# A change to a kernel

A Trainium2 kernel in Tile for eight cores. Each change is traced through the code before it is run; then its result is given, and at the end why.

## The inputs

From the reference program:

~~~python
D_MODEL = 1024
BATCH = 1
SEQ = 1024
DEPTH = 1
HEAD_DIM = 64
NSA_HEADS = 8
NSA_KV_HEADS = 2
SWA_HEADS = 8
SWA_KV_HEADS = 2
CMP_BLOCK = 32
CMP_STRIDE = 16
CMP_HIDDEN = 256
SLC_BLOCK = 64
N_SELECT = 16
NSA_WINDOW = 512
SWA_WINDOW = 128
Q_BLOCK = 128
RMS_EPS = 1e-6
NEG = -1e30
BIG = 1e30
NSA_WIDTH = NSA_HEADS * HEAD_DIM
SWA_WIDTH = SWA_HEADS * HEAD_DIM
KV_NSA = NSA_KV_HEADS * HEAD_DIM
KV_SWA = SWA_KV_HEADS * HEAD_DIM
SPLIT_SIZES = (NSA_WIDTH, 2 * KV_NSA, 2 * KV_NSA, 2 * KV_NSA, 3 * NSA_HEADS, NSA_WIDTH,
               SWA_WIDTH, 2 * KV_SWA, SWA_WIDTH, 2 * D_MODEL)
D_IN = sum(SPLIT_SIZES)
kernel_name = 'hybrid_nsa_swa_sink_gated_block'
_drawn_inputs = setup_float32
def setup_float32(seed: int = 0) -> dict:
    key = jax.random.key(0)
    ks = jax.random.split(key, 20)
    D, L, dh = D_MODEL, DEPTH, HEAD_DIM
    nrm = lambda k, shape, fan: jax.random.normal(k, shape, jnp.float32) * (fan ** -0.5)
    return {
        'x': jax.random.normal(ks[0], (BATCH, SEQ, D), jnp.float32),
        'c': jax.random.normal(ks[1], (BATCH, D), jnp.float32),
        'w_ada': nrm(ks[2], (L, D, 3 * D), D) * 0.5,
        'b_ada': 0.01 * jax.random.normal(ks[3], (L, 3 * D), jnp.float32),
        'g_pre': 1.0 + 0.05 * jax.random.normal(ks[4], (L, D), jnp.float32),
        'g_post': 1.0 + 0.05 * jax.random.normal(ks[5], (L, D), jnp.float32),
        'w_in': nrm(ks[6], (L, D, D_IN), D),
        'pe_cmp_k': 0.02 * jax.random.normal(ks[7], (L, CMP_BLOCK, dh), jnp.float32),
        'pe_cmp_v': 0.02 * jax.random.normal(ks[8], (L, CMP_BLOCK, dh), jnp.float32),
        'w_cmp_k1': nrm(ks[9], (L, CMP_BLOCK * dh, CMP_HIDDEN), CMP_BLOCK * dh),
        'w_cmp_k2': nrm(ks[10], (L, CMP_HIDDEN, dh), CMP_HIDDEN),
        'w_cmp_v1': nrm(ks[11], (L, CMP_BLOCK * dh, CMP_HIDDEN), CMP_BLOCK * dh),
        'w_cmp_v2': nrm(ks[12], (L, CMP_HIDDEN, dh), CMP_HIDDEN),
        'w_o_nsa': nrm(ks[13], (L, NSA_WIDTH, D), NSA_WIDTH),
        'w_o_swa': nrm(ks[14], (L, SWA_WIDTH, D), SWA_WIDTH),
        'w_out': nrm(ks[15], (L, D, D), D),
        'sinks': jax.random.normal(ks[16], (L, SWA_HEADS), jnp.float32),
    }
def setup_float32(seed=0):
    import zlib
    import numpy as np
    out = dict(_drawn_inputs(seed))
    spreads = {}
    factors = {'b_ada': 4.259, 'pe_cmp_k': 64.0, 'pe_cmp_v': 8.0}
    for name, (base, spread) in spreads.items():
        noise = np.random.default_rng([zlib.crc32(name.encode()), seed]).standard_normal(out[name].shape)
        drawn = base * np.exp(spread * noise) if base else spread * noise
        out[name] = __import__('jax').numpy.asarray(drawn.astype(out[name].dtype))
    for name, factor in factors.items():
        out[name] = (out[name] * factor).astype(out[name].dtype)
    return out
def setup_inputs():
    return {k: jnp.asarray(v).astype(jnp.bfloat16) for k, v in setup_float32(0).items()}
~~~

## The kernel

This version passes the check below. Parts that the changes do not touch are left out, as marked.

~~~python
import functools
import ml_dtypes
import numpy as np
import concourse.bass as bass
from concourse import mybir
from concourse.kernels.custom_comms.operand import DstId
from concourse.libnrt import get_dma_mask_from_physical, logical_to_physical_core_id
BF = mybir.dt.bfloat16
F32 = mybir.dt.float32
ACT = mybir.ActivationFunctionType
ALU = mybir.AluOpType
AX = mybir.AxisListType
N = 8
S = 1024
D = 1024
P = 128
# ... lines 17 to 19 left out
EPS = 1e-6
KA = 100
SINK = 64
# ... lines 23 to 29 left out
def _const_tables():
    i = np.arange(P)
    ident = np.eye(P)
# ... lines 33 to 45 left out
def _aug_tables():
# ... lines 47 to 49 left out
    for h in range(8):
        sl = 2.0 ** (-(h + 1))
# ... lines 52 to 71 left out
def _chip(arm):
    r = arm.logical % N
    base = arm.logical - r
    return r, [_phys(arm.node_id_4, base + t) for t in range(N)], int(arm) % 128
def _masks(me, cores, per):
    order = sorted(range(len(cores)), key=lambda t: bin(get_dma_mask_from_physical(me, cores[t])).count("1"))
    taken, out = 0, [0] * len(cores)
    for t in order:
        free = get_dma_mask_from_physical(me, cores[t]) & ~taken
        mine = [e for e in range(16) if free >> e & 1][:per]
        assert len(mine) == per
        out[t] = sum(1 << e for e in mine)
        taken |= out[t]
    return out
def kernel(tc, ins, outs):
    nc = tc.nc
    out = outs[0]
    w_in = ins["w_in"]
# ... lines 90 to 93 left out
    ET = mybir.EngineType
    with tc.sbuf_pool(name="sb", bufs=1) as sb, tc.sbuf_pool(name="wk", bufs=2) as wk, tc.psum_pool(
        name="ps", bufs=6
    ) as psA, tc.psum_pool(name="pso", bufs=2) as psO:
        def T(name, shape, dt=BF):
            return sb.tile(shape, dt, name=name)
        def bank():
            return psA.tile([P, 512], F32, name="bank", tag="bank")
        def tileO():
            return psO.tile([P, 512], F32, name="op", tag="op")
        xn_mine = T("xn_mine", [P, 4, 8, P])
# ... lines 105 to 107 left out
        gate_mine = T("gate_mine", [P, 1], F32)
        gate_all = T("gate_all", [P, 8, 1], F32)
        kraw = T("kraw", [P, S])
        ka = {b: T("ka_" + b, [P, S]) for b in ("s", "w", "b")}
        va = {b: T("va_" + b, [P, 8, 65]) for b in ("s", "w", "b")}
        gi_mine = T("gi_mine", [P, 8, 4], F32)
# ... lines 114 to 130 stand in the diff
            def transfer(arm, phys, mask, sem, pieces):
                to = DstId(rid=arm.pa.rid, pnc=phys % N)
                return bass.RemoteDMATransfer(
                    dma_engine_mask=mask,
                    pieces=[
                        ([src], [bass.Dst(dst, rid=to.rid, pnc=to.pnc, write_sem=sem.sem)]) for src, dst in pieces
                    ],
                )
            def exchange(build, local=None):
                for arm in tc.SwitchCoreId([ET.Pool], n=512):
                    r, cores, me = _chip(arm)
                    tr = build(arm, r, cores, me)
                    if tr:
                        cc.remote_dma_fused(tr, local_sem=local)
            x_h = T("x_h", [P, 4, D])
            xv = ins["x"][0].rearrange("(t p) d -> p t d", p=P)
# ... lines 147 to 150 left out
            nc.vector.memset(epsd[:, 0:1], EPS * D)
            nc.vector.memset(epsd[:, 1:2], EPS)
            warm = T("warm", [P, 1], F32)
            c1 = T("c1", list(c1_np.shape))
            w_ada = T("w_ada", [P, 8, 384])
            wav = ins["w_ada"][0].rearrange("(k p) c -> p k c", p=P)
            nc.sync.dma_start(out=x_h[:, 0:1, :], in_=xv[:, 0:1, :])
            nc.scalar.dma_start(out=c1[:, 0:384], in_=c1_d[:, 0:384])
            nc.scalar.dma_start(out=cT[:], in_=ins["c"][0].rearrange("(k p) -> p k", p=P))
            nc.scalar.activation(out=warm[:], in_=epsd[:, 0:1], func=ACT.Sqrt)
            nc.sync.dma_start(out=x_h[:, 1:2, :], in_=xv[:, 1:2, :])
            nc.sync.dma_start(out=x_h[:, 2:4, :], in_=xv[:, 2:4, :])
            pid = nc.sync.partition_id()
            nc.sync.dma_start(out=w_ada[:, :, 0:256], in_=wav[:, :, bass.ds(pid * 256, 256)])
            nc.sync.dma_start(out=bT[:, 0:2], in_=ins["b_ada"][0, bass.ds(pid * 256, 256)].rearrange("(j p) -> p j", p=P))
            ident = c1[:, 0:128]
# ... lines 167 to 185 left out
            kc = T("kc", [P, P])
# ... lines 187 to 197 left out
            def norm(i):
                xt = x_h[:, i, :]
                ss = wk.tile([P, 1], F32, name="ss", bufs=4)
                if i % 2 == 0:
                    junk = wk.tile([P, D], BF, name="junk", bufs=1)
# ... lines 203 to 213 left out
                for h in range(2):
                    tp = bank()
                    for k in range(4):
                        kk = 4 * h + k
                        nc.tensor.matmul(tp[:, k * P : (k + 1) * P], lhsT=x_h[:, i, kk * P : (kk + 1) * P], rhs=dg[:], start=True, stop=True)
                    dst = xn_mine[:, i, 4 * h : 4 * h + 4, :].rearrange("p k r -> p (k r)")
# ... lines 220 to 223 left out
                def send_xn(arm, r, cores, me):
                    pair = [cores[r], cores[r ^ 1]]
                    m = _masks(me, pair, 8)
                    src = xn_mine[:, i].rearrange("p k s -> p (k s)")
                    dst = xn_all[:, (r % 2) * 4 + i].rearrange("p k s -> p (k s)")
# ... lines 229 to 233 left out
            for _ in range(10):
# ... lines 235 to 237 left out
            mps = bank()
# ... lines 239 to 243 left out
            nc.vector.tensor_tensor(out=mod_mine[:], in0=mps[:, 0:2], in1=bT[:, 0:2], op=ALU.add)
            def send_mod(arm, r, cores, me):
                m = _masks(me, cores, 2)
                return [transfer(arm, cores[t], m[t], e1, [(mod_mine[:], mod_all[:, r, :])]) for t in range(N)]
            exchange(send_mod, loc)
            norm(2)
            norm(3)
            idle = bank()
            for _ in range(5):
                nc.tensor.matmul(idle[:], lhsT=ident, rhs=x_h[:, 0, 0:512], start=True, stop=True)
            nc.scalar.activation(out=warm[:], in_=xn_mine[:, 3, 7, 0:1], func=ACT.Tanh)
            nc.vector.tensor_copy(out=w_sb[:, 0, 128:130], in_=xn_mine[:, 3, 3, 126:128])
            nc.scalar.copy(out=w_sb[:, 0, 130:132], in_=xn_mine[:, 3, 7, 126:128])
            wload(128, 64, pid * 64)
            wload(192, 64, pid * 64 + 1816)
# ... lines 259 to 261 left out
            nc.sync.dma_start(out=pe[:, 0:64], in_=ins["pe_cmp_k"][0])
            nc.sync.dma_start(out=pe[:, 64:128], in_=ins["pe_cmp_v"][0])
            w1 = T("w1", [P, 32, 64])
            for kv, name in enumerate(("w_cmp_k1", "w_cmp_v1")):
                nc.sync.dma_start(
                    out=w1[64 * kv : 64 * kv + 64], in_=ins[name][0].rearrange("(t d) c -> d t c", t=32)
                )
            cc.wait_inc(e1, 16, acquire=[mod_all[:]])
            mod = mod_all[:].rearrange("p r j -> p (r j)")
            amul = T("amul", [P, 8], F32)
# ... lines 272 to 281 stand in the diff
                    op1=ALU.add,
                )
            shf = T("shf", [P, 8])
            nc.vector.tensor_copy(out=shf[:], in_=mod[:, 0:8])
            for k in range(8):
                nc.vector.tensor_scalar(
                    out=ws[:, k, 0:128], in0=w_sb[:, k, 0:128], scalar1=amul[:, k : k + 1], scalar2=None, op0=ALU.mult
                )
            pid_v = nc.vector.partition_id()
            bps = tileO()
            bc = T("bc", [P, 8], F32)
            def bias(j):
# ... lines 294 to 297 left out
            bias(0)
            idle = bank()
            for _ in range(5):
                nc.tensor.matmul(idle[:], lhsT=ident, rhs=x_h[:, 0, 0:512], start=True, stop=True)
# ... lines 302 to 304 left out
            cc.wait_inc(e0, 64, acquire=[xn_all[:]])
            def proj(j, h, between=None):
                ps = bank()
                for k in range(8):
                    if k == 4 and between:
                        between()
                    nc.tensor.matmul(
                        ps[:], lhsT=ws[:, k, j * P : (j + 1) * P], rhs=xn_all[:, 4 * h : 4 * h + 4, k, :], start=k == 0, stop=k == 7
                    )
                return ps
            kvT = T("kvT", [P, S])
            def values_of(h):
                vps = psO.tile([P, 4, 64], BF, name="vps", tag="op")
# ... lines 318 to 320 left out
                def send_kv(arm, r, cores, me):
# ... lines 322 to 325 left out
                    if b == 0:
                        pieces = [(kvT[:, hs], kraw[:, hs])]
                    else:
                        n = "swb"[b - 1]
                        vs = slice(4 * h, 4 * h + 4)
                        pieces = [
# ... lines 332 to 336 left out
            def kv_out(h, ps):
                m = h * 512 + (256 if h else 512)
                nc.vector.tensor_scalar(
                    out=kvT[:, h * 512 : m], in0=ps[:, 0 : m - h * 512], scalar1=bc[:, 0:1], scalar2=None, op0=ALU.add
                )
                if h:
                    nc.scalar.activation(out=kvT[:, m : m + 256], in_=ps[:, 256:512], func=ACT.Identity, bias=bc[:, 0:1])
            kv_out(0, proj(0, 0))
            kv_out(1, proj(0, 1, lambda: values_of(0)))
            bias(1)
            nc.vector.tensor_scalar(out=bc[:, 3:4], in0=bps[:, 1:2], scalar1=0.125, scalar2=None, op0=ALU.mult)
            peT = T("peT", [P, 32])
            hps = bank()
            hb = T("hb", [P, 2], F32)
            def hidden(col, n, rhs):
                for t in range(32):
                    for kv in range(2):
                        pr = slice(64 * kv, 64 * kv + 64)
                        nc.tensor.matmul(hps[pr, col : col + n], lhsT=w1[pr, t, :], rhs=rhs(pr, t), start=t == 0, stop=t == 31)
            def positions():
                pps = psO.tile([P, 32], BF, name="pps", tag="op")
                nc.tensor.transpose(pps[:], pe[:], c1[0:32, 0:32])
                nc.vector.tensor_copy(out=peT[:], in_=pps[:])
                hidden(64, 1, lambda pr, t: peT[pr, t : t + 1])
                nc.vector.tensor_copy(out=hb[:, 0:1], in_=hps[:, 64:65])
                nc.vector.tensor_scalar(out=hb[:, 1:2], in0=hps[:, 64:65], scalar1=0.5, scalar2=None, op0=ALU.mult)
            q2 = T("q2", [P, 2, S])
            qa, qb = q2[:, 0, :], q2[:, 1, :]
            for h in range(2):
                hs = slice(h * 512, (h + 1) * 512)
                ps = proj(1, h, None if h else lambda: values_of(1))
                if h == 0:
                    positions()
                nc.vector.tensor_scalar(
                    out=qa[0:64, hs], in0=ps[0:64, :], scalar1=0.125, scalar2=bc[0:64, 3:4], op0=ALU.mult, op1=ALU.add
                )
                nc.scalar.activation(out=qb[0:64, hs], in_=ps[64:128, :], func=ACT.Identity, scale=0.125, bias=bc[64:128, 3:4])
            zs = T("zs", [P, S])
            def z_half(h):
                ps = proj(2, h)
                thz = wk.tile([P, 512], BF, name="thz", bufs=1)
# ... lines 378 to 386 stand in the diff
                far = {"s": -1, "w": i - 4, "b": i - 1}[b]
                return [(j, "diag" if j == i else "far" if j == far else "") for j in range(lo, i + 1)]
            def row_max_unit(i, unit):
                qs = slice(i * P, (i + 1) * P)
                ps = bank()
                segs = []
                for u, (b, j, m, part) in enumerate(unit):
                    if segs and segs[-1][0] == b:
                        segs[-1][2] += 1
                        segs[-1][4].append(m)
                    else:
                        segs.append([b, u, 1, j, [m], part])
                for b, u0, n, j0, ms, _ in segs:
                    kt, _, qt = wb[b]
                    masked = [(u, m) for u, m in enumerate(ms) if m]
                    nc.tensor.matmul(
                        ps[:, u0 * P : (u0 + n) * P], lhsT=qt[0:KA, qs], rhs=kt[0:KA, j0 * P : (j0 + n) * P], start=True, stop=not masked
                    )
                    for x, (u, m) in enumerate(masked):
                        nc.tensor.matmul(
                            ps[:, (u0 + u) * P : (u0 + u + 1) * P],
                            lhsT=ident,
                            rhs=diag_s if m == "diag" else far_s,
                            start=False,
                            stop=x == len(masked) - 1,
                        )
                for b, u0, n, _, _, part in segs:
                    nc.vector.tensor_reduce(
                        out=pm[:, i, "swcb".index(b), part : part + 1], in_=ps[:, u0 * P : (u0 + n) * P], axis=AX.X, op=ALU.max, negate=True
                    )
            def row_max_units(i):
                blk = [("b", j, m, 0) for j, m in blocks("b", i)]
                for b in "ws":
                    bl = blocks(b, i)
                    if b == "s" and len(blk) % 4 and len(bl) > 4 - len(blk) % 4 and len(bl) <= 4:
                        blk += [None] * (4 - len(blk) % 4)
                    base = len(blk)
                    parts = [(base + u) // 4 for u in range(len(bl))]
                    for u, (j, m) in enumerate(bl):
                        blk.append((b, j, m, parts[u] - parts[0]))
                res = []
                for u in range(0, len(blk), 4):
                    res.append([x for x in blk[u : u + 4] if x])
                return res
            def put_max(i):
                nc.vector.tensor_reduce(out=negw[:, i, 64:68], in_=pm[:, i], axis=AX.X, op=ALU.min)
                ps = bank()
                nc.tensor.matmul(ps[0:68, 0:128], lhsT=negw[:, i, :], rhs=ident, start=True, stop=True)
                nc.scalar.copy(out=q2[64:68, :, i * P : (i + 1) * P], in_=ps[64:68, 0:128].unsqueeze(1).to_broadcast([4, 2, P]))
            def scores(unit):
                ps = bank()
                for u, (i, b, j, m, _, _) in enumerate(unit):
# ... lines 439 to 443 left out
                    else:
                        kt, _, qt = wb[b]
# ... lines 446 to 477 left out
            def finish_a(i):
                o4 = ops[i][:, 0:260].rearrange("p (b c) -> p b c", c=65)
                sm = wk.tile([P, 4], F32, name="sm")
                nc.vector.scalar_tensor_tensor(
                    out=sm[:], in0=o4[:, :, 64], scalar=1e-30, in1=gi[:, i, :], op0=ALU.max, op1=ALU.mult
                )
                rc = wk.tile([P, 4], F32, name="rc")
                nc.vector.reciprocal(out=rc[:], in_=sm[:])
                on = ons[i] = wk.tile([P, 4, 64], BF, name="on")
                nc.vector.tensor_tensor(
                    out=on[:], in0=o4[:, :, 0:64], in1=rc[:].unsqueeze(2).to_broadcast([P, 4, 64]), op=ALU.mult
                )
            ogT = T("ogT", [P, S])
            def finish_b(i):
                qs = slice(i * P, (i + 1) * P)
                on = ons.pop(i)
                tp = ops.pop(i)[:, 260:388]
                nc.tensor.matmul(tp[64:128, :], lhsT=on[:, 1, :], rhs=ident, start=True, stop=True)
                for n, b in enumerate((0, 2, 3)):
                    nc.tensor.matmul(tp[0:64, :], lhsT=on[:, b, :], rhs=ident, start=n == 0, stop=n == 2)
                nc.vector.tensor_tensor(out=ogT[:, qs], in0=tp, in1=zs[:, qs], op=ALU.mult)
            def merge(g):
                ps = bank()
                for c in range(4):
                    for k in range(8):
                        nc.tensor.matmul(
                            ps[:, c * P : (c + 1) * P],
                            lhsT=wm[:, k, (4 * g + c) * P : (4 * g + c + 1) * P],
                            rhs=hT[:, k, :],
# ... lines 507 to 525 stand in the diff
            gpost = T("gpost", [P, 8])
            def aug(dst, kind, n):
                nc.sync.dma_start(out=dst, in_=aug_d[bass.ds(pid, 1), kind, :, :n].rearrange("o r c -> (o r) c"))
            nc.vector.tensor_copy(out=qa[64:KA, 0:2], in_=vsend[64:KA, 7, 62:64])
# ... lines 530 to 535 stand in the diff
            aug(ka["w"][64:KA], 2, S)
            aug(ka["b"][64:KA], 3, S)
            nc.sync.dma_start(out=c1[:, 384:], in_=c1_d[:, 384:])
            nc.sync.dma_start(out=w_ada[:, :, 256:384], in_=wav[:, :, bass.ds(pid * 128 + 2048, 128)])
            nc.sync.dma_start(out=bT[:, 2:3], in_=ins["b_ada"][0, bass.ds(pid * 128 + 2048, 128)].rearrange("(j p) -> p j", p=P))
# ... lines 541 to 555 stand in the diff
            gx = T("gx", [P, 24], F32)
            nc.scalar.activation(out=gx[:], in_=gps[:, 0:24], func=ACT.Tanh, scale=0.5)
            nc.vector.tensor_scalar(out=gx[:], in0=gx[:], scalar1=0.25, scalar2=0.25, op0=ALU.mult, op1=ALU.add)
            nc.vector.tensor_scalar(out=gx[:], in0=gx[:], scalar1=1e-30, scalar2=None, op0=ALU.max)
            for c, j in ((0, 0), (2, 2), (3, 1)):
# ... lines 561 to 569 stand in the diff
                    nc.tensor.matmul(mps[:, 0:1], lhsT=w_ada[:, k, 256:384], rhs=cT[:, k : k + 1], start=k == 0, stop=k == 7)
                nc.vector.tensor_tensor(out=gate_mine[:], in0=mps[:, 0:1], in1=bT[:, 2:3], op=ALU.add)
                def send_gate(arm, r, cores, me):
                    m = _masks(me, cores, 2)
                    return [transfer(arm, cores[t], m[t], eg, [(gate_mine[:], gate_all[:, r, :])]) for t in range(N)]
                exchange(send_gate, loc)
            nsink = T("nsink", [P, 1], F32)
            nc.vector.tensor_scalar(out=nsink[:], in0=sink[:], scalar1=-1.0, scalar2=None, op0=ALU.mult)
            nc.vector.tensor_scalar(out=pm[:, :, 3, 3], in0=pm[:, :, 3, 3], scalar1=nsink[:], scalar2=None, op0=ALU.min)
            cc.wait_inc(e2, 32, acquire=[kraw[:]] + [ka[b][0:64, :] for b in ka] + [va[b][:] for b in va])
            kr = kraw[:].rearrange("p (b t) -> p b t", t=16)
            hidden(0, NCB, lambda pr, t: kr[pr, t // 16 : t // 16 + NCB, t % 16])
            hth = T("hth", [P, 64], F32)
            hsb = T("hsb", [P, 64], F32)
            nc.scalar.activation(out=hth[:, 0:NCB], in_=hps[:, 0:NCB], func=ACT.Tanh, scale=0.5, bias=hb[:, 1:2])
            nc.vector.tensor_scalar(out=hsb[:, 0:NCB], in0=hps[:, 0:NCB], scalar1=hb[:, 0:1], scalar2=None, op0=ALU.add)
            nc.vector.scalar_tensor_tensor(
                out=hid_mine[:, 0:NCB], in0=hth[:, 0:NCB], scalar=1.0, in1=hsb[:, 0:NCB], op0=ALU.add, op1=ALU.mult
            )
            def send_hid(arm, r, cores, me):
                mates = cores[r - r % 4 : r - r % 4 + 4]
                m = _masks(me, mates, 4)
                b = r % 4
                pieces = [
# ... lines 594 to 596 left out
                return [transfer(arm, mates[t], m[t], e5, pieces) for t in range(4)]
            exchange(send_hid, loc)
            gate_send()
            cc.wait_inc(
                loc,
                16 * 10,
                acquire_for_writing=[xn_mine[:], mod_mine[:], kvT[:], vsend[:], gate_mine[:], hid_mine[:], gi_mine[:]],
                block_collective=True,
            )
            wm = T("wm", [P, 8, 2 * D])
# ... lines 607 to 618 stand in the diff
                kcp = bank()
                for c in range(2):
                    nc.tensor.matmul(kcp[0:64, 0:NCB], lhsT=w2[:, 0, c, :], rhs=hid[:, c, 0:NCB], start=c == 0, stop=c == 1)
                for c in range(2):
                    nc.tensor.matmul(kcp[0:NCB, 64:128], lhsT=hid[:, c, 64 : 64 + NCB], rhs=w2[:, 1, c, :], start=c == 0, stop=c == 1)
                nc.vector.tensor_scalar(out=kc[0:64, :NCB], in0=kcp[0:64, 0:NCB], scalar1=0.5, scalar2=None, op0=ALU.mult)
                nc.scalar.mul(out=vc[0:NCB, 0:64], in_=kcp[0:NCB, 64:128], mul=0.5)
            def max_cmp():
                cps = bank()
                nc.tensor.matmul(cps[:, 0 : 8 * NCB], lhsT=ident, rhs=cm_s, start=True, stop=False)
                for t in range(8):
                    nc.tensor.matmul(
                        cps[:, t * NCB : (t + 1) * NCB], lhsT=qa[0:KA, t * P : (t + 1) * P], rhs=kc[0:KA, 0:NCB], start=False, stop=t == 7
# ... lines 632 to 635 left out
            row_max(0)
            bias(2)
            nc.vector.tensor_copy(out=bc[:, 2:3], in_=bps[:, 2:3])
            nc.vector.tensor_scalar(out=bc[:, 4:5], in0=bps[:, 2:3], scalar1=0.5, scalar2=None, op0=ALU.mult)
            for k in range(8):
# ... lines 641 to 647 stand in the diff
            due = {}
            step = 0
# ... lines 650 to 786 stand in the diff
~~~

## The check

Each version is built for the chip and then run in the instruction-level simulator with its race detector on. The run must end, and the outputs must be finite and agree with the reference within bounds. A version can fail by a data race, a semaphore race, a deadlock, NaN or inf, wrong values, a read of memory that it has not written, or a refusal by the build. The simulator fills memory that was never written with NaN and refuses most reads of bytes that still belong to an earlier tile. Tile gives a tile its slot at its first write; tiles of one tag take their slots in the order in which the code first writes them, while other ready work may be reordered; a deadlock over slots is found when the kernel is built.

## Change 1, to the kernel above

~~~diff
--- before.py
+++ after.py
@@ -114,17 +114,19 @@
         gi = T("gi", [P, 8, 4], F32)
         hid_mine = T("hid_mine", [P, 64])
         hid = T("hid", [P, 2, 128])
-        rec_a = T("rec_a", [P, 4, P])
-        rec_b = T("rec_b", [P, 4, P])
-        rec_o = T("rec_o", [P, 8, D])
+        rec_a = T("rec_a", [P, 2, 4, 64])
+        rec_b = T("rec_b", [P, 2, 4, 64])
+        rec_o = T("rec_o", [P, 2, 8, 512])
         shared = [xn_all[:], mod_all[:], gate_all[:], gi[:], kraw[:], hid[:], rec_a[:], rec_b[:], rec_o[:]]
         shared += [ka[b][0:64, :] for b in ka] + [va[b][:] for b in va]
-        def block_of(r):
-            return (r % 2) * 4 + r // 2
-        with tc.collective(replica_groups=[list(range(N))], shared_outs=shared, sems=12) as cc, tc.manual_schedule(
+        def row_of(r, ph):
+            return (r % 2) * 512 + ph * 256 + (r // 2) * 64
+        with tc.collective(replica_groups=[list(range(N))], shared_outs=shared, sems=14) as cc, tc.manual_schedule(
             engines={ET.SP, ET.PE}
         ):
-            e0, e1, eg, e2, e5, e3 = cc.sems[:6]
+            e0, e1, eg, e2, e5, _ = cc.sems[:6]
+            e3 = [cc.sems[5], cc.sems[12]]
+            loc4 = cc.sems[13]
             e4 = cc.sems[6:10]
             loc = cc.sems[10]
             eb = cc.sems[11]
@@ -272,10 +274,13 @@
             nc.vector.scalar_tensor_tensor(out=amul[:], in0=mod[:, 8:16], scalar=1.0, in1=gpre[:], op0=ALU.add, op1=ALU.mult)
             hT = T("hT", [P, 8, P])
             pid_p = nc.gpsimd.partition_id()
+            xn_halves = xn_mine[:].rearrange("p (f t) k (h r) -> p f t k h r", f=2, h=2)
             for k in range(8):
                 nc.gpsimd.tensor_scalar(
-                    out=hT[:, k, :],
-                    in0=xn_mine[:, bass.ds(pid_p // 2, 1), k, :].rearrange("p o r -> p (o r)"),
+                    out=hT[:, k, :].rearrange("p (f r) -> p f r", f=2),
+                    in0=xn_halves[:, :, bass.ds(pid_p // 4, 1), k, bass.ds((pid_p // 2) % 2, 1), :].rearrange(
+                        "p f o q r -> p (f o q) r"
+                    ),
                     scalar1=amul[:, k : k + 1],
                     scalar2=mod[:, k : k + 1],
                     op0=ALU.mult,
@@ -378,9 +383,9 @@
                 zl = wk.tile([P, 512], BF, name="zl", bufs=1)
                 nc.scalar.activation(out=thz[:], in_=ps[:], func=ACT.Tanh, scale=0.5, bias=bc[:, 4:5])
                 nc.scalar.activation(out=zl[:], in_=ps[:], func=ACT.Identity, bias=bc[:, 2:3])
-                nc.vector.scalar_tensor_tensor(
-                    out=zs[:, h * 512 : (h + 1) * 512], in0=thz[:], scalar=1.0, in1=zl[:], op0=ALU.add, op1=ALU.mult
-                )
+                zh = zs[:, h * 512 : (h + 1) * 512]
+                nc.gpsimd.tensor_tensor(out=zh, in0=thz[:], in1=zl[:], op=ALU.mult)
+                nc.gpsimd.tensor_tensor(out=zh, in0=zh, in1=zl[:], op=ALU.add)
             wb = {"s": (ka["s"], va["s"], qa), "w": (ka["w"], va["w"], qa), "b": (ka["b"], va["b"], qb)}
             def blocks(b, i):
                 lo = {"s": 0, "w": max(0, i - 4), "b": max(0, i - 1)}[b]
@@ -507,19 +512,23 @@
                             start=k == 0,
                             stop=k == 7,
                         )
-                nc.scalar.activation(out=mt_all[:, g, :], in_=ps[:], func=ACT.Tanh, scale=0.5)
-            mt_all = T("mt_all", [P, 4, 512])
+                nc.scalar.activation(out=mt_all[:, g].rearrange("p c r -> p (c r)"), in_=ps[:], func=ACT.Tanh, scale=0.5)
+            mt_all = T("mt_all", [P, 4, 4, P])
             def gate_row():
                 cc.wait_inc(eg, 16, acquire=[gate_all[:]])
                 gp = T("gp", [P, 8])
                 nc.vector.tensor_tensor(out=gp[:], in0=gate_all[:].rearrange("p r j -> p (r j)"), in1=gpost[:], op=ALU.mult)
-                for h in range(2):
-                    ps = bank()
-                    for k in range(4):
+                ps = bank()
+                for k in range(4):
+                    for h in range(2):
                         nc.tensor.matmul(
-                            ps[:, k * P : (k + 1) * P], lhsT=gp[:, 4 * h + k : 4 * h + k + 1].to_broadcast([P, P]), rhs=ident, start=True, stop=True
+                            ps[64 * h : 64 * h + 64, k * P : (k + 1) * P],
+                            lhsT=gp[:, 4 * h + k : 4 * h + k + 1].to_broadcast([P, 64]),
+                            rhs=ident,
+                            start=True,
+                            stop=True,
                         )
-                    nc.scalar.copy(out=grow[:, h * 512 : (h + 1) * 512], in_=ps[:])
+                nc.scalar.copy(out=grow[:], in_=ps[:])
             def row_max(i):
                 for u in row_max_units(i):
                     row_max_unit(i, u)
@@ -530,6 +539,8 @@
             nc.vector.tensor_copy(out=w_sb[:, 0, 256:258], in_=vsend[:, 7, 62:64])
             nc.vector.tensor_copy(out=w_sb[:, 0, 320:322], in_=vsend[:, 7, 62:64])
             nc.vector.tensor_copy(out=w_ada[:, 0, 256:258], in_=vsend[:, 7, 62:64])
+            sink = T("sink", [P, 1])
+            nc.sync.dma_start(out=sink[:], in_=ins["sinks"][0:1, bass.ds(pid, 1)].broadcast_to([P, 1]))
             aug(qa[64:KA], 0, S)
             aug(qb[64:KA], 0, S)
             aug(ka["s"][64:KA], 1, S)
@@ -541,15 +552,14 @@
             wload(256, 64, pid * 64 + 1304)
             wload(320, 64, pid * 64 + 2584)
             aug(kc[64:KA], 4, P)
-            nc.sync.dma_start(out=kc[96:97, SINK : SINK + 1], in_=ins["sinks"][0:1, bass.ds(pid, 1)])
-            sink = T("sink", [P, 1])
-            nc.sync.dma_start(out=sink[:], in_=ins["sinks"][0:1, bass.ds(pid, 1)].broadcast_to([P, 1]))
             w2 = T("w2", [P, 2, 2, 64])
             nc.sync.dma_start(out=w2[:, 0], in_=ins["w_cmp_k2"][0].rearrange("(c p) d -> p c d", p=P))
             nc.sync.dma_start(out=w2[:, 1], in_=ins["w_cmp_v2"][0].rearrange("(c p) d -> p c d", p=P))
             cmt = T("cmt", [P, S])
             nc.sync.dma_start(out=cmt[:], in_=cmt_d[:, :])
             nc.sync.dma_start(out=gpost[:], in_=ins["g_post"][0].rearrange("(k p) -> p k", p=P))
+            nc.sync.dma_start(out=kc[96:97, SINK : SINK + 1], in_=ins["sinks"][0:1, bass.ds(pid, 1)])
+            xres = T("xres", [P, 2, 512])
             gps = bank()
             for k in range(8):
                 nc.tensor.matmul(gps[:, 0:24], lhsT=hT[:, k, :], rhs=wg[:, k, :], start=k == 0, stop=k == 7)
@@ -561,9 +571,16 @@
                 nc.vector.reciprocal(out=gi_mine[:, :, c], in_=gx[:, 8 * j : 8 * j + 8])
             def send_branch(arm, r, cores, me):
                 m = _masks(me, cores, 2)
-                return [transfer(arm, cores[t], m[t], eb, [(gi_mine[:, t, :], gi[:, block_of(r), :])]) for t in range(N)]
+                res = []
+                for t in range(N):
+                    pieces = []
+                    for ph in range(2):
+                        r0 = row_of(r, ph)
+                        pieces.append((gi_mine[64 * ph : 64 * ph + 64, t, :], gi[r0 % P : r0 % P + 64, r0 // P, :]))
+                    res.append(transfer(arm, cores[t], m[t], eb, pieces))
+                return res
             exchange(send_branch, loc)
-            grow = T("grow", [P, D])
+            grow = T("grow", [P, 512])
             def gate_send():
                 mps = bank()
                 for k in range(8):
@@ -607,12 +624,18 @@
             woa = T("woa", [P, 4, D])
             wob = T("wob", [P, 4, D])
             wout = T("wout", [P, 8, D])
+            xg = ins["x"][0].rearrange("(f g p) c -> g p f c", f=2, g=4)
             nc.vector.tensor_copy(out=wm[:, 0, 0:2], in_=hid_mine[:, 60:62])
             nc.vector.tensor_copy(out=wm[:, 0, 2:3], in_=gate_mine[:])
             for h in range(2):
                 nc.sync.dma_start(out=wm[:, :, h * D : (h + 1) * D], in_=wv[:, :, 3096 + h * D : 3096 + (h + 1) * D])
             nc.sync.dma_start(out=woa[:], in_=ins["w_o_nsa"][0].rearrange("(k p) d -> p k d", p=P))
             nc.sync.dma_start(out=wob[:], in_=ins["w_o_swa"][0].rearrange("(k p) d -> p k d", p=P))
+            for h in range(2):
+                nc.sync.dma_start(
+                    out=xres[64 * h : 64 * h + 64],
+                    in_=xg[bass.ds(pid // 2, 1), :, :, h * 512 : (h + 1) * 512].rearrange("o p f c -> (o p) f c"),
+                )
             nc.sync.dma_start(out=wout[:], in_=ins["w_out"][0].rearrange("(k p) d -> p k d", p=P))
             def finish_cmp():
                 cc.wait_inc(e5, 16, acquire=[hid[:]])
@@ -641,7 +664,112 @@
                 nc.scalar.mul(out=ws[:, k, 256:384], in_=w_sb[:, k, 256:384], mul=amul[:, k : k + 1])
             z_half(0)
             put_max(0)
-            row_max(1)
+            row_max(4)
+            mt = mt_all[:].rearrange("p g c r -> p (g c) r")
+            yss = T("yss", [P, 2, 2], F32)
+            yb0 = T("yb0", [P, 2], F32)
+            yrs = T("yrs", [P, 2], F32)
+            yg = T("yg", [P, 2, 2, 256])
+            fin = T("fin", [P, 2, 2, 256])
+            us = [T(f"u{ph}", [P, 8, 64]) for ph in range(2)]
+            def output_u(ph):
+                cc.wait_inc(e3[ph], 16, acquire=[rec_a[:, ph], rec_b[:, ph]])
+                for h in range(2):
+                    ya, yb = bank(), bank()
+                    for dst, w, rec in ((ya, woa, rec_a), (yb, wob, rec_b)):
+                        for c in range(4):
+                            for k in range(4):
+                                nc.tensor.matmul(
+                                    dst[:, c * 64 : (c + 1) * 64],
+                                    lhsT=w[:, k, (4 * h + c) * P : (4 * h + c + 1) * P],
+                                    rhs=rec[:, ph, k, :],
+                                    start=k == 0,
+                                    stop=k == 3,
+                                )
+                    t12 = []
+                    for n, src in enumerate((ya, yb)):
+                        t = wk.tile([P, 4, 64], BF, name=f"t{n}")
+                        t12.append(t)
+                        nc.vector.scalar_tensor_tensor(
+                            out=t[:],
+                            in0=mt[:, 8 * n + 4 * h : 8 * n + 4 * h + 4, 64 * ph : 64 * ph + 64],
+                            scalar=1.0,
+                            in1=src[:, 0:256].rearrange("p (c r) -> p c r", c=4),
+                            op0=ALU.add,
+                            op1=ALU.mult,
+                        )
+                    nc.vector.tensor_tensor(out=us[ph][:, 4 * h : 4 * h + 4, :], in0=t12[0][:], in1=t12[1][:], op=ALU.add)
+            def output_y(ph):
+                yo = [bank() for _ in range(2)]
+                for kk in range(2):
+                    for n in range(2):
+                        for k in range(4 * kk, 4 * kk + 4):
+                            for h in range(2):
+                                c0 = h * 512 + n * 256
+                                nc.tensor.matmul(
+                                    yo[n][64 * h : 64 * h + 64, 0:256],
+                                    lhsT=us[ph][:, k, :],
+                                    rhs=wout[:, k, c0 : c0 + 256],
+                                    start=k == 0,
+                                    stop=k == 7,
+                                )
+                for n in range(2):
+                    jk = wk.tile([P, 256], BF, name="jk")
+                    nc.scalar.activation(out=jk[:], in_=yo[n][:, 0:256], func=ACT.Square, scale=0.5, accum_out=yss[:, ph, n : n + 1])
+                for n in range(2):
+                    nc.vector.tensor_tensor(out=yg[:, ph, n, :], in0=yo[n][:, 0:256], in1=grow[:, n * 256 : (n + 1) * 256], op=ALU.mult)
+            def output_fin(ph):
+                ysum = wk.tile([P, 1], F32, name="ysum")
+                nc.vector.tensor_tensor(out=ysum[:], in0=yss[:, ph, 0:1], in1=yss[:, ph, 1:2], op=ALU.add)
+                for h in range(2):
+                    nc.vector.tensor_scalar(
+                        out=yb0[64 * h : 64 * h + 64, ph : ph + 1],
+                        in0=ysum[64 - 64 * h : 128 - 64 * h],
+                        scalar1=4.0 / D,
+                        scalar2=4.0 * EPS,
+                        op0=ALU.mult,
+                        op1=ALU.add,
+                    )
+                nc.scalar.activation(out=yrs[:, ph : ph + 1], in_=ysum[:], func=ACT.Sqrt, bias=yb0[:, ph : ph + 1], scale=4.0 / D)
+                nc.vector.reciprocal(out=yrs[:, ph : ph + 1], in_=yrs[:, ph : ph + 1])
+                for n in range(2):
+                    sl = slice(n * 256, (n + 1) * 256)
+                    nc.vector.scalar_tensor_tensor(
+                        out=fin[:, ph, n, :], in0=yg[:, ph, n, :], scalar=yrs[:, ph : ph + 1], in1=xres[:, ph, sl], op0=ALU.mult, op1=ALU.add
+                    )
+                    def send_out(arm, r, cores, me):
+                        m = _masks(me, [cores[0]], 8)[0]
+                        return [transfer(arm, cores[0], m, e4[2 * ph + n], [(fin[:, ph, n, :], rec_o[:, ph, r, sl])])]
+                    exchange(send_out, loc4)
+            def store(ph):
+                for arm in tc.SwitchCoreId([ET.Pool, ET.SP], n=512):
+                    r, cores, me = _chip(arm)
+                    if r == 0:
+                        for n in range(2):
+                            sl = slice(n * 256, (n + 1) * 256)
+                            cc.wait_inc(e4[2 * ph + n], 64, acquire=[rec_o[:, ph, :, sl]])
+                            for h in range(2):
+                                for e in range(2):
+                                    c0 = h * 512 + n * 256
+                                    nc.sync.dma_start(
+                                        out=out[0, e * 512 + ph * 256 : e * 512 + ph * 256 + 256, c0 : c0 + 256].rearrange(
+                                            "(g p) c -> p g c", g=4
+                                        ),
+                                        in_=rec_o[64 * h : 64 * h + 64, ph].rearrange("p (g e) c -> p e g c", e=2)[:, e, :, sl],
+                                    )
+            def send_o(ph):
+                def build(arm, r, cores, me):
+                    m = _masks(me, cores, 2)
+                    pr = slice(64 * (r % 2), 64 * (r % 2) + 64)
+                    res = []
+                    for t in range(N):
+                        rows = slice(row_of(t, ph), row_of(t, ph) + 64)
+                        pieces = [(ogT[0:64, rows], rec_a[pr, ph, r // 2, :]), (ogT[64:128, rows], rec_b[pr, ph, r // 2, :])]
+                        res.append(transfer(arm, cores[t], m[t], e3[ph], pieces))
+                    return res
+                exchange(build)
+            SEQ = [0, 4, 1, 5, 2, 6, 3, 7]
+            POS = {i: n for n, i in enumerate(SEQ)}
             AHEAD = 2
             LAG = 2
             pending = []
@@ -650,137 +778,68 @@
             def drain(keep):
                 while len(pending) > keep:
                     unit, pt = pending.pop(0)
-                    for x in [x for x in due if due[x] <= step or any(x == y[0] - 2 for y in unit)]:
+                    for x in [x for x in due if due[x] <= step or any(POS[x] == POS[y[0]] - 2 for y in unit)]:
                         del due[x]
                         finish_b(x)
+                        if POS[x] == 3:
+                            send_o(0)
                     values(unit, pt)
                     for x in unit:
                         if x[1] == "c":
                             due[x[0]] = step + 2
-            for i in range(8):
-                blk = [(i - 1, "c", 0, "", True, True)] if i > 1 else []
+            for pos, i in enumerate(SEQ):
+                blk = [(SEQ[pos - 1], "c", 0, "", True, True)] if pos > 1 and pos != 4 else []
                 for b in "wsb":
                     bl = blocks(b, i)
                     blk += [(i, b, j, m, u == 0, u == len(bl) - 1) for u, (j, m) in enumerate(bl)]
-                if i in (1, 7):
-                    blk.append((7 if i == 7 else 0, "c", 0, "", True, True))
+                if pos in (1, 3, 7):
+                    blk.append((0 if pos == 1 else i, "c", 0, "", True, True))
                 units = [blk[u : u + 4] for u in range(0, len(blk), 4)]
-                ahead = row_max_units(i + AHEAD) if i + AHEAD < 8 else []
+                nxt = SEQ[pos + AHEAD] if pos + AHEAD < 8 else None
+                ahead = row_max_units(nxt) if nxt is not None else []
                 for n, unit in enumerate(units):
+                    if pos == 1 and n == 0:
+                        put_max(SEQ[0])
+                        put_max(SEQ[1])
                     pt = scores(unit)
-                    if i == 1 and n == 0:
-                        put_max(0)
-                        put_max(1)
-                    if n == 0 and 1 < i + 1 < 8:
-                        put_max(i + 1)
+                    if n == 0 and 0 < pos < 7:
+                        put_max(SEQ[pos + 1])
                     take = len(ahead) if n == len(units) - 1 else -(-len(ahead) // (len(units) - n))
                     for u in ahead[:take]:
-                        row_max_unit(i + AHEAD, u)
+                        row_max_unit(nxt, u)
                     ahead = ahead[take:]
                     drain(LAG - 1)
                     pending.append((unit, pt))
                     step += 1
-                    if i == 0:
-                        put_max(1)
+                    if pos == 0:
+                        put_max(SEQ[1])
                         finish_cmp()
                         z_half(1)
                         max_cmp()
                         cc.wait_inc(eb, 16, acquire=[gi[:]])
-                    if i == 5 and n == 0:
+                    if n == 1 and pos in (2, 3, 4):
+                        merge(pos - 2)
+                    if pos == 4 and n == 0:
                         gate_row()
-                    if i >= 6 and n == 1:
-                        merge(i - 6)
+                    if pos == 5 and n == 1:
+                        merge(3)
+                    if pos == 7 and n == 0:
+                        output_u(0)
             drain(1)
             step += 1
             for x in list(due):
-                if x < 7:
+                if x != SEQ[7]:
                     del due[x]
                     finish_b(x)
             drain(0)
-            merge(2)
-            finish_b(7)
-            def send_o(arm, r, cores, me):
-                m = _masks(me, cores, 2)
-                pr = slice(64 * (r % 2), 64 * (r % 2) + 64)
-                res = []
-                for t in range(N):
-                    rows = slice(block_of(t) * P, (block_of(t) + 1) * P)
-                    res.append(
-                        transfer(
-                            arm, cores[t], m[t], e3, [(ogT[0:64, rows], rec_a[pr, r // 2, :]), (ogT[64:128, rows], rec_b[pr, r // 2, :])]
-                        )
-                    )
-                return res
-            exchange(send_o)
-            merge(3)
-            nc.scalar.activation(out=warm[:], in_=mt_all[:, 3, 0:1], func=ACT.Sqrt, scale=0.0)
-            cc.wait_inc(e3, 16, acquire=[rec_a[:], rec_b[:]])
-            u = T("u", [P, 8, P])
-            uf = u[:].rearrange("p k r -> p (k r)")
-            for h in range(2):
-                ya, yb = bank(), bank()
-                for c in range(4):
-                    for dst, w, rec in ((ya, woa, rec_a), (yb, wob, rec_b)):
-                        for k in range(4):
-                            nc.tensor.matmul(
-                                dst[:, c * P : (c + 1) * P],
-                                lhsT=w[:, k, (4 * h + c) * P : (4 * h + c + 1) * P],
-                                rhs=rec[:, k, :],
-                                start=k == 0,
-                                stop=k == 3,
-                            )
-                sl = slice(h * 512, (h + 1) * 512)
-                t1 = wk.tile([P, 512], BF, name="t1")
-                t2 = wk.tile([P, 512], BF, name="t2")
-                nc.vector.scalar_tensor_tensor(out=t1[:], in0=mt_all[:, h, :], scalar=1.0, in1=ya[:], op0=ALU.add, op1=ALU.mult)
-                nc.vector.scalar_tensor_tensor(out=t2[:], in0=mt_all[:, 2 + h, :], scalar=1.0, in1=yb[:], op0=ALU.add, op1=ALU.mult)
-                nc.vector.tensor_tensor(out=uf[:, sl], in0=t1[:], in1=t2[:], op=ALU.add)
-            yo = [bank() for _ in range(4)]
-            for kk in range(2):
-                for h in range(4):
-                    for k in range(4 * kk, 4 * kk + 4):
-                        nc.tensor.matmul(
-                            yo[h][:, 0:256], lhsT=u[:, k, :], rhs=wout[:, k, h * 256 : (h + 1) * 256], start=k == 0, stop=k == 7
-                        )
-            yss = T("yss", [P, 4], F32)
-            jk = wk.tile([P, D], BF, name="junk", bufs=1)
-            yg = T("yg", [P, 4, 256])
-            fin = T("fin", [P, D])
-            yb0 = T("yb0", [P, 2], F32)
-            for h in range(4):
-                sl = slice(h * 256, (h + 1) * 256)
-                nc.scalar.activation(out=jk[:, sl], in_=yo[h][:, 0:256], func=ACT.Square, scale=0.5, accum_out=yss[:, h : h + 1])
-                if h == 2:
-                    nc.vector.tensor_tensor(out=yb0[:, 0:1], in0=yss[:, 0:1], in1=yss[:, 1:2], op=ALU.add)
-                    nc.vector.tensor_tensor(out=yb0[:, 0:1], in0=yb0[:, 0:1], in1=yss[:, 2:3], op=ALU.add)
-                    nc.vector.tensor_scalar(out=yb0[:, 1:2], in0=yb0[:, 0:1], scalar1=4.0 / D, scalar2=4.0 * EPS, op0=ALU.mult, op1=ALU.add)
-                if h < 3:
-                    nc.vector.tensor_tensor(out=yg[:, h, :], in0=yo[h][:, 0:256], in1=grow[:, sl], op=ALU.mult)
-            yrs = T("yrs", [P, 1], F32)
-            nc.scalar.activation(out=yrs[:], in_=yss[:, 3:4], func=ACT.Sqrt, bias=yb0[:, 1:2], scale=4.0 / D)
-            nc.vector.reciprocal(out=yrs[:], in_=yrs[:])
-            for n in range(4):
-                sl = slice(n * 256, (n + 1) * 256)
-                if n == 3:
-                    nc.vector.tensor_tensor(out=yg[:, 3, :], in0=yo[3][:, 0:256], in1=grow[:, sl], op=ALU.mult)
-                nc.vector.scalar_tensor_tensor(
-                    out=fin[:, sl], in0=yg[:, n, :], scalar=yrs[:], in1=x_h[:, bass.ds(pid_v // 2, 1), sl].rearrange("p o c -> p (o c)"), op0=ALU.mult, op1=ALU.add
-                )
-                def send_out(arm, r, cores, me):
-                    if r == 0:
-                        return []
-                    m = _masks(me, [cores[0]], 8)[0]
-                    return [transfer(arm, cores[0], m, e4[n], [(fin[:, sl], rec_o[:, block_of(r), sl])])]
-                exchange(send_out)
-            for arm in tc.SwitchCoreId([ET.Pool, ET.SP], n=512):
-                r, cores, me = _chip(arm)
-                if r == 0:
-                    for n in range(2):
-                        sl = slice(n * 512, (n + 1) * 512)
-                        nc.sync.dma_start(out=out[0, 0:P, sl], in_=fin[:, sl])
-                    for n in range(4):
-                        sl = slice(n * 256, (n + 1) * 256)
-                        cc.wait_inc(e4[n], 56, acquire=[rec_o[:, :, sl]])
-                        nc.sync.dma_start(
-                            out=out[0, P:, sl].rearrange("(t p) d -> p t d", p=P), in_=rec_o[:, 1:, sl]
-                        )
+            finish_b(SEQ[7])
+            send_o(1)
+            nc.scalar.activation(out=warm[:], in_=ogT[:, 7 * P : 7 * P + 1], func=ACT.Sqrt, scale=0.0)
+            output_y(0)
+            output_fin(0)
+            output_u(1)
+            output_y(1)
+            output_fin(1)
+            store(0)
+            store(1)
+            cc.wait_inc(loc4, 32, acquire_for_writing=[fin[:]], block_collective=True)
~~~

### Trace

**Step 1. The diff, hunk by hunk.**
- Buffers: `rec_a`, `rec_b` become [P,2,4,64], `rec_o` [P,2,8,512]; `block_of` becomes `row_of`; sems 12 to 14, with `e3` a pair and `loc4` new.
- `hT` on Pool: two dynamic indices into `xn_mine`.
- `z_half`: one Vector op becomes two Pool ops over `zs`.
- `mt_all` is [P,4,4,P]; `gate_row` fills one bank; `grow` is [P,512].
- `sink` load earlier, `kc` sink cell later, new `xres`.
- `send_branch`: two pieces of 64 partitions.
- `xres` loads on SP.
- Tail: `output_u`, `output_y`, `output_fin`, `store`, `send_o(ph)`, `SEQ` order, a closing `loc4` wait.

**Step 2. Which rows does a core own?** `x_h` [P,4,D] is filled from `xv[:, 0:1]`, `1:2`, `2:4` with no core index, yet the xn exchange places it at `(r % 2) * 4 + i`. The core's `x` must therefore already be its 512-row half. Then `"(f g p) c -> g p f c"` with f=2, g=4 gives p=64, and the row in the half is f*256 + g*64 + p. With g = `pid // 2` this equals `row_of` less its `(r % 2) * 512`. The source [64,2,512] fits `xres[64 * h : 64 * h + 64]`. Had `x` held 1024 rows, p would be 128 and the shape would fail; the old residual `x_h[:, bass.ds(pid_v // 2, 1), sl]` confirms the half.

**Step 3. hT.** `xn_mine` splits as t*128 + h*64 + r inside f*256. For pid 6: t = 1, h = 1, offset 192, and `row_of` gives 3*64 = 192. For pid 2: t = 0, h = 1, offset 64, agreeing. Input [P,2,64] meets output [P,2,64]. Merging `(f o q)` is sound since o and q have size 1. Operands are SBUF, legal for Pool.

**Step 4. z_half.** (th)(zl) + zl equals (th+1)zl. The second op reads partitions that the same Q7 core wrote, since each core owns its own 16 partitions in both, so the Trainium skill's warning about a different core's writes does not bite. `thz` and `zl` are SBUF.

**Step 5. gi.** hT column 64*ph + r becomes the partition of `gps`. For r=3, ph=1: r0 = 512+256+64 = 832, so `gi[64:128, 6]`, which is row 832. Each transfer still carries one two-engine mask; 8 senders x 2 = 16 meets `cc.wait_inc(eb, 16`.

**Step 6. gate_row.** Partitions 64h.. get column 4h+k at k*128, so `grow[64h+r, j]` is gate column h*512 + j. Each matmul is complete on its own; `start=True` clears bits, not data, over a bank and its quadrants (the Trainium skill, PSUM), so earlier columns survive.

**Step 7. Tile order.** `SEQ` = 0,4,1,5,2,6,3,7. The `c` entries: pos 1 appends 0; pos 2 leads with 4; pos 3 leads with 1 and appends 5; pos 4 none; pos 5 leads with 2; pos 6 with 6; pos 7 with 3 and appends 7. Each tile once, after its other branches.

Are row maxima ready? `row_max(0)` and `row_max(4)` precede the loop; pos 0 does tile 1, pos 1 tile 5, pos 2 tile 2, and so on. `put_max(SEQ[pos+1])` comes at pos 1 to 6, so tile 7 at pos 6. Tiles 0 and 4 get a second `put_max` at pos 1, before scores, after `max_cmp` at pos 0. `max_cmp` now runs with row 64:68 set for tiles 0 and 4 where before it was 0 and 1; the pm initial values are left out, but the treatment of tile 4 is the one tile 1 had.

**Step 8. Can the two `op` slots deadlock?** Opening pos 2 forces `finish_b` of POS 0 (tile 0, whose c was in pos 1's last unit). Pos 3 forces tile 4, pos 4 tile 1, pos 5 tile 5 at the latest, pos 6 tile 2, pos 7 tile 6. At most two are live. `bps` last serves `bias(2)` before the loop.

**Step 9. send_o(0).** Phase 0 rows are 0..255 and 512..767, tiles 0,1,4,5, exactly POS 0..3. It is issued after `finish_b(5)`; tile 1 became due at pos 3's first unit and tile 5 at its last, so 5 is last. `due` holds 5 before pos 5, so the branch is reached inside `drain`. Later `finish_b` calls write other columns of `ogT`, so the send without a local semaphore is not overwritten. Count per phase: 8 x 2 = 16, each phase on its own semaphore.

**Step 10. PE waiting at pos 7.** `output_u(0)` needs every core's `send_o(0)`, issued in pos 4 or 5 and depending on nothing later. No cycle. Merges 0 to 2 fall at pos 2,3,4 with n == 1: pos 2 has 1+2+2+2 = 7 blocks, two units; pos 4 has 9, three units. `merge(3)` is at pos 5, so `mt` is full.

**Step 11. output_u and output_y banks.** `ya` is written wholly before `yb`, keeping ring order; four groups per bank run one after another. In `mt`, index 8n+4h+c is g = 2n+h, matching the old use. In `output_y`, groups for h=0 and h=1 interleave in one bank but sit on partitions 0-63 and 64-127. Does one `start` wipe the other's partial sum? The zero region is the written quadrants only, so no. Two yo banks plus earlier ones stay within six, each released by reads that need no later PE work.

**Step 12. Norm.** `yss` holds half-row sums. `yb0[0:64]` takes `ysum[64:128]` and the reverse; one input, starts 0 and 64. Sqrt of own*4/D plus bias gives the full mean plus 4 EPS, the old formula. `fin` adds `xres` at the same half and columns; both inputs start at partition 0.

**Step 13. Output counts.** Each send uses 8 engines: 8 senders give 64 on `e4[2 * ph + n]`, now core 0 included, which the old 56 = 7x8 confirms. `loc4`: four sends x 8 = 32, as waited. `loc` keeps its ten sends of 16. Enough engines to self? `send_xn` already asserts 8 for the own core. In `store`, r = 2g+e goes to row e*512 + ph*256 + g*64 + p, as sent.

**Step 14. Moved loads and space.** `sink` is loaded before `nsink`. The `kc` cell still follows `aug(kc...)` and precedes `max_cmp`. Space: `xres` adds 2 KiB and `jk` 1, while `grow` gives back 1 and t tiles 2. Growth is close to nil.

**Step 15. Weighing.** No fault followed from the printed lines. The riskiest new access is the early read of `ogT` by `send_o(0)` while later tiles still write it; `rows = slice(row_of(t, ph), row_of(t, ph) + 64)` closes it, since those columns are final. Remaining doubt lies in the builder's view of the two-index Pool operand and the second `block_collective` wait. The forecast is a pass.

Verdict before the run: it passes the check (chance of passing: 77 in 100).

### Result

The version passed the check.

## Why change 1 passed

A near version deadlocked:

~~~text
concourse.bass_interp.DeadlockException: Deadlock detected!
 Core 5 deadlocked waiting for Sem97 (barrier_Pool_Activation_PE_DVE_SP_release), sem=0 is_ge 1 in instruction I-31787
 Core 5 deadlocked waiting for Sem97 (barrier_Pool_Activation_PE_DVE_SP_release), sem=0 is_ge 1 in instruction I-31785
~~~

From that version to this one:

~~~diff
--- before.py
+++ after.py
@@ -843,3 +843,3 @@
             store(0)
             store(1)
-            cc.wait_inc(loc4, 64, acquire_for_writing=[fin[:]], block_collective=True)
+            cc.wait_inc(loc4, 32, acquire_for_writing=[fin[:]], block_collective=True)
~~~

The place that could most easily have broken is the closing count, `cc.wait_inc(loc4, 32, acquire_for_writing=[fin[:]], block_collective=True)`. Each `send_out` makes a single transfer, to `cores[0]`, under `_masks(me, [cores[0]], 8)[0]`, so eight engines take part. `exchange(send_out, loc4)` runs for ph 0 and 1 and n 0 and 1, which is four times on every core: 4 x 8 = 32. The older `loc` sends whose masks are printed spread over 16 engines (8 x 2 or 4 x 4), so 16 each is right in `16 * 10`, while 16 per `send_out` would give 64.

The near version differs only in that constant. Its message names Core 5 waiting on `barrier_Pool_Activation_PE_DVE_SP_release` and not `loc4`. The likely chain is that Pool never gets past a count of 64 when only 32 come, so the barrier is never released.

Two rules decide: from the code, one increment per engine in the mask; from the tools' settled behaviour, `block_collective=True` makes this an executed Pool wait, and announced counts are waited for at the kernel's end. The pass is the simulator's; a chip run is not run.

The trace in hindsight. Step 13 decided it: "four sends x 8 = 32" is the count that the near version got wrong.

Step 10 is false in "pos 4 has 9, three units". At pos 4, tile 2 gets no `c` entry, so it has 3 + 3 + 2 = 8 blocks and two units; `n == 1` is still reached, so `merge(2)` still runs.

Step 12 is false in "`yss` holds half-row sums". Each `yss[:, ph, n]` sums 256 of the row's 1024 columns, a quarter row; `ysum`, which adds the two, holds the half-row sum, so the formula that follows stands.

Step 2 inferred the 512-row half of `x` from the loads. Step 7 left the initial `pm` values open, and the ten sends of 16 in step 13 lean partly on left-out `send_xn` and `send_kv` lines. The result settles both closing doubts: the build took the two-index Pool operand, and the second `block_collective` wait completes.

To carry over. When a new completion semaphore gets an executed wait, recount its total from the masks of the sends that feed it, engines per transfer times transfers times exchanges, instead of carrying over the per-send figure of another semaphore.
